# A change to a kernel

A Trainium2 kernel in Tile. Each change is traced through the code before it is run; then its result is given, and at the end why.

## The inputs

From the reference program:

~~~python
D_MODEL = 2048
BATCH = 1
SEQ = 256
DEPTH = 1
D_MIX = D_MODEL
D_GMLP = D_MIX // 2
GMLP_GROUPS = 8
GMLP_GROUP_DIM = D_GMLP // GMLP_GROUPS
GMLP_CHUNK = 128
D_MLSTM = D_MIX - D_GMLP
MLSTM_HEADS = 4
MLSTM_HEAD_DIM = D_MLSTM // MLSTM_HEADS
MLSTM_CHUNK = 128
CONV_WIDTH = 4
PEER_HEADS = 8
PEER_N_KEYS = 128
PEER_N_EXPERTS = PEER_N_KEYS * PEER_N_KEYS
PEER_QUERY_DIM = 256
PEER_HALF_DIM = PEER_QUERY_DIM // 2
PEER_TOPK = 16
PEER_TOKEN_BLOCK = 128
N_MOD = 6
EPS = 1e-6
IN_COLS = 2 * D_GMLP + 4 * D_MLSTM + 2 * MLSTM_HEADS
IN_SPLITS = (D_GMLP, 2 * D_GMLP, 2 * D_GMLP + 2 * D_MLSTM,
             2 * D_GMLP + 3 * D_MLSTM, 2 * D_GMLP + 4 * D_MLSTM)
kernel_name = "hybrid_gmlp_mlstm_peer_block"
_drawn_inputs = setup_inputs
def setup_inputs(seed: int = 0) -> dict:
    key = jax.random.key(seed)
    ks = jax.random.split(key, 24)
    nrm = jax.random.normal
    D, H, dh = D_MODEL, MLSTM_HEADS, MLSTM_HEAD_DIM
    b_gates = jnp.concatenate(
        [0.1 * nrm(ks[6], (DEPTH, H)),
         jnp.linspace(3.0, 6.0, H)[None, :] + 0.1 * nrm(ks[7], (DEPTH, H))], axis=-1)
    return {
        "x": nrm(ks[0], (BATCH, SEQ, D)),
        "c": nrm(ks[1], (BATCH, D)),
        "ada_w": nrm(ks[2], (DEPTH, D, N_MOD * D)) * (0.5 * D ** -0.5),
        "ada_b": 0.02 * nrm(ks[3], (DEPTH, N_MOD * D)),
        "norm_mix_g": 1.0 + 0.02 * nrm(ks[4], (DEPTH, D)),
        "w_in": nrm(ks[5], (DEPTH, D, IN_COLS)) * D ** -0.5,
        "b_gates": b_gates,
        "conv_w": nrm(ks[8], (DEPTH, CONV_WIDTH, 2 * D_MLSTM)) * CONV_WIDTH ** -0.5,
        "conv_b": 0.02 * nrm(ks[9], (DEPTH, 2 * D_MLSTM)),
        "gmlp_norm_g": 1.0 + 0.02 * nrm(ks[10], (DEPTH, GMLP_GROUPS, GMLP_GROUP_DIM)),
        "gmlp_w_spatial": nrm(ks[11], (DEPTH, GMLP_GROUPS, GMLP_CHUNK, GMLP_CHUNK)) * (0.5 * GMLP_CHUNK ** -0.5),
        "gmlp_b_spatial": 1.0 + 0.02 * nrm(ks[12], (DEPTH, GMLP_GROUPS, GMLP_CHUNK)),
        "mlstm_norm_g": 1.0 + 0.02 * nrm(ks[13], (DEPTH, H, dh)),
        "w_out": nrm(ks[14], (DEPTH, D_MIX, D)) * D_MIX ** -0.5,
        "norm_ffn_g": 1.0 + 0.02 * nrm(ks[15], (DEPTH, D)),
        "peer_w_query": nrm(ks[16], (DEPTH, D, PEER_HEADS * PEER_QUERY_DIM)) * D ** -0.5,
        "peer_sub_keys_1": nrm(ks[17], (DEPTH, PEER_N_KEYS, PEER_HALF_DIM)) * PEER_HALF_DIM ** -0.5,
        "peer_sub_keys_2": nrm(ks[18], (DEPTH, PEER_N_KEYS, PEER_HALF_DIM)) * PEER_HALF_DIM ** -0.5,
        "peer_expert_down": nrm(ks[19], (DEPTH, PEER_N_EXPERTS, D)) * D ** -0.5,
        "peer_expert_up": nrm(ks[20], (DEPTH, PEER_N_EXPERTS, D)) * PEER_HEADS ** -0.5,
        "final_norm_g": 1.0 + 0.02 * nrm(ks[21], (D,)),
    }
def setup_inputs(seed=0):
    import zlib
    import numpy as np
    out = dict(_drawn_inputs(seed))
    spreads = {}
    factors = {'ada_b': 2.924,
     'norm_mix_g': 8.0,
     'conv_b': 200.0,
     'gmlp_norm_g': 64.0,
     'gmlp_b_spatial': 24.904,
     'mlstm_norm_g': 200.0,
     'norm_ffn_g': 50.392,
     'final_norm_g': 7.368,
     'conv_w': 8.0}
    for name, (base, spread) in spreads.items():
        noise = np.random.default_rng([zlib.crc32(name.encode()), seed]).standard_normal(out[name].shape)
        drawn = base * np.exp(spread * noise) if base else spread * noise
        out[name] = __import__('jax').numpy.asarray(drawn.astype(out[name].dtype))
    for name, factor in factors.items():
        out[name] = (out[name] * factor).astype(out[name].dtype)
    return out
~~~

## The kernel

This version passes the check below. Parts that the changes do not touch are left out, as marked.

~~~python
from contextlib import ExitStack
import concourse.bass as bass
import concourse.tile as tile
from concourse import mybir
from concourse.masks import make_identity
from concourse._compat import with_exitstack
F32 = mybir.dt.float32
F32R = mybir.dt.float32r
BF16 = mybir.dt.bfloat16
U32 = mybir.dt.uint32
I32 = mybir.dt.int32
AF = mybir.ActivationFunctionType
ALU = mybir.AluOpType
AX = mybir.AxisListType
PSUM = bass.MemoryType.PSUM
DRAM = bass.MemoryType.DRAM
P = 128
D = 2048
KT = D // P
T = 256
EPS = 1e-6
NE = 128
NS_E = NE - 1
TOPK = 16
NEG = -3.0e38
BIG = 3.0e4
N_NATIVE_O = 0
BG_RATE = 2.48
TCH = 64
GP = 8
NR, NA, NS, NW = 5, 4, 3, 3
# ... lines 32 to 37 stand in the diff
HP2 = 200
@with_exitstack
def block_kernel(ctx: ExitStack, tc: tile.TileContext, I: dict, out: bass.AP):
    nc = tc.nc
    cst = ctx.enter_context(tc.tile_pool(name="cst", bufs=1))
    dr = ctx.enter_context(tc.tile_pool(name="dr", bufs=1, space=DRAM))
    wp = ctx.enter_context(tc.tile_pool(name="wp", bufs=2))
    psp = ctx.enter_context(tc.tile_pool(name="psp", bufs=8, space=PSUM))
    agD = dr.tile([NS_E * P + 1, 2 * T], F32, name="agD")
    agV = agD[0 : NS_E * P, :].rearrange("(i p) c -> p i c", p=P)
    x1D = dr.tile([2, P, D], F32, name="x1D")
    gfD = dr.tile([1, D], F32, name="gfD")
    def bank(name):
        return psp.tile([P, 512], F32, tag="bank", name=name)
    mm = nc.tensor.matmul
    cT = cst.tile([P, KT], F32, name="cT")
    nc.sync.dma_start(cT, I["cT"])
    xp_cm = tc.tile_pool(name="xp", bufs=1, side="right")
    xp = xp_cm.__enter__()
    xT = xp.tile([P, KT, T], F32, name="xT")
    nc.scalar.dma_start(xT, I["xT"])
    adaB = cst.tile([P, 96], F32, name="adaB")
    nc.scalar.dma_start(adaB, I["adaB"])
    gmixT = cst.tile([P, KT], F32, name="gmixT")
    nc.scalar.dma_start(gmixT, I["gmixT"])
    gffnT = cst.tile([P, KT], F32, name="gffnT")
    nc.scalar.dma_start(gffnT, I["gffnT"])
    ident = cst.tile([P, P], F32, name="ident")
    make_identity(nc, ident)
    ones = cst.tile([P, P], F32, name="ones")
    nc.gpsimd.memset(ones, 1.0)
    junk = cst.tile([P, 1], F32, name="junk")
    epst = cst.tile([P, 1], F32, name="epst")
    nc.gpsimd.memset(epst, EPS)
    sT = cst.tile([P, KT], F32, name="sT")
    nc.scalar.activation(sT, cT, AF.Silu)
    shiftM = cst.tile([P, KT], F32, name="shiftM")
    gsM = cst.tile([P, KT], F32, name="gsM")
    gateM = cst.tile([P, KT], F32, name="gateM")
    shiftF = cst.tile([P, KT], F32, name="shiftF")
    gsF = cst.tile([P, KT], F32, name="gsF")
# ... lines 79 to 120 left out
    def load_split(src, slots=None):
        raw = load_raw(src)
        Hs, Ls = [], []
        for q in range(2):
# ... lines 125 to 130 left out
            with tc.high_priority(offset=HP):
                nc.scalar.activation(H, r, AF.Copy)
                last_l[0] = nc.vector.tensor_tensor(L, r, H.bitcast(F32), op=ALU.subtract).ins
            Hs.append(H)
            Ls.append(L)
        return Hs, Ls
    def gemm_t(src, hT, name, order=tuple(range(KT))):
# ... lines 138 to 140 left out
        for q in range(2):
            for n in range(8 * q, 8 * q + 8):
                ks = slice((n % 8) * P, (n % 8 + 1) * P)
                for x in range(2):
                    mm(o, H[q][:, ks], hT[:, order[n], x, :], start=(n == 0 and x == 0), stop=False)
            for n in range(8 * q, 8 * q + 8):
                ks = slice((n % 8) * P, (n % 8 + 1) * P)
                mm(o, L[q][:, ks], hT[:, order[n], 0, :], start=False, stop=(n == KT - 1))
        return ps
    def half_w(banks, Hs, Ls, hT, q):
        for k in range(8 * q, 8 * q + 8):
            ks = slice((k % 8) * P, (k % 8 + 1) * P)
# ... lines 153 to 157 left out
        for k in range(8 * q, 8 * q + 8):
            ks = slice((k % 8) * P, (k % 8 + 1) * P)
# ... lines 160 to 167 left out
    def join(dst, ps):
        nc.scalar.activation(dst, ps[:, T:], AF.Copy)
        nc.vector.tensor_tensor(dst, ps[:, :T], dst, op=ALU.add)
    def rstd_bcast(ps, tmp_pool, name):
        sd = tmp_pool.tile([P, T], F32, tag="rstd", name=name + "_sd")
        nc.scalar.activation(sd, ps[:, :T], AF.Sqrt, bias=epst, scale=1.0 / D)
        r = tmp_pool.tile([P, T], F32, tag="rstd", name=name)
        nc.vector.reciprocal(r, sd)
        return r
    def emit_h(hT, k, xhat, h32, gs, shift):
        nc.scalar.activation(h32, xhat, AF.Identity, scale=gs[:, k : k + 1], bias=shift[:, k : k + 1])
        nc.scalar.activation(hT[:, k, 0, :], h32, AF.Copy)
        nc.vector.tensor_tensor(hT[:, k, 1, :], h32, hT[:, k, 0, :].bitcast(F32), op=ALU.subtract)
# ... lines 181 to 186 left out
    for q in range(4):
        sq = pa.tile([P, 1536], F32, tag="w3", name="sq")[:, :1024].rearrange("p (a b) -> p a b", a=4)
        nc.scalar.activation(sq, xT[:, 4 * q : 4 * q + 4, :], AF.Square)
        for j in range(4):
            mm(ps_n[:, :T], ones, sq[:, j, :], start=(q == 0 and j == 0), stop=(q == 3 and j == 3))
# ... lines 192 to 196 left out
        for tt in range(2):
# ... lines 198 to 257 left out
    for i in range(2):
        pd = mx.tile([P, T + 3], F32, name=f"pad{i}")
        nc.gpsimd.memset(pd[:, 0:3], 0.0)
        pads.append(pd)
# ... lines 262 to 279 left out
    vn = my.tile([P, 2, D], F32, tag="vn", name="vn")
    for tt in range(2):
        for c in range(2):
            nc.scalar.activation(vn[:, tt, c * 512 : (c + 1) * 512], ps_v[tt][c], AF.Gelu)
        nc.scalar.activation(vn[:, tt, 1024:1536], ps_v[tt][2], AF.Copy)
# ... lines 285 to 287 left out
    nc.scalar.activation(ipre, ps_g[0:4, :T], AF.Identity, bias=bgt[0:4])
    fpre = rows("fpre")
    nc.scalar.activation(fpre, ps_g[32:36, :T], AF.Identity, bias=bgt[32:36])
    ra = rows("ra")
    nc.scalar.activation(ra, fpre, AF.Abs)
    nc.scalar.activation(ra, ra, AF.Exp, scale=-1.0)
    nc.scalar.activation(ra, ra, AF.Ln, bias=one4[:, 0:1])
    lf = fpre
    nc.vector.scalar_tensor_tensor(lf, fpre, 0.0, ra, op0=ALU.min, op1=ALU.subtract)
# ... lines 297 to 299 left out
    nc.vector.tensor_tensor(gr, ipre, Bc, op=ALU.subtract)
# ... lines 301 to 304 left out
    nc.scalar.activation(flr, flr, AF.Exp, scale=-1.0)
    ps_v1 = [bank("ps_v1a"), bank("ps_v1b")]
    for q in range(4):
        H, L = load_split(I["w_v1"][q])
        for j in range(4):
            k = 4 * q + j
            h_, l_ = (m[j // 2][:, (j % 2) * 512 : (j % 2 + 1) * 512] for m in (H, L))
            for tt in range(2):
                ts_ = slice(tt * P, (tt + 1) * P)
# ... lines 314 to 317 left out
    for tt in range(2):
        nc.scalar.activation(vn[:, tt, 1536:2048], ps_v1[tt], AF.Copy)
# ... lines 320 to 325 left out
    for h in range(4):
# ... lines 327 to 329 left out
        nc.vector.scalar_tensor_tensor(e[:, :T], psM[:, :T], gcol[:, h : h + 1], bigm, op0=ALU.subtract, op1=ALU.max)
        nc.vector.scalar_tensor_tensor(
            e[:, T:384], psM[:, P:T], gcol[:, 4 + h : 5 + h], bigm[:, :P], op0=ALU.subtract, op1=ALU.max
        )
        nc.scalar.activation(e, e, AF.Exp, scale=-1.0)
        E.append(e)
    for tt in range(2):
        vg = vn[:, tt, 0:1024]
        sq = mx.tile([P, 4, T], F32, tag="sq", bufs=1, name="sqv")
        nc.scalar.activation(sq.rearrange("p a b -> p (a b)"), vg, AF.Square)
        st = mx.tile([P, 8], F32, tag="vst", bufs=4, name="vst")
        nc.vector.tensor_reduce(
            st, sq.rearrange("p a b -> p (a b)").rearrange("p (g c) -> p g c", g=8), axis=AX.X, op=ALU.add
        )
        sd = mx.tile([P, 8], F32, tag="vst", bufs=4, name="vsd")
        nc.scalar.activation(sd, st, AF.Sqrt, bias=epst, scale=1.0 / P)
        rv = mx.tile([P, 8], F32, tag="vst", bufs=4, name="vrv")
        nc.vector.reciprocal(rv, sd)
# ... lines 348 to 366 left out
    def conv_tile(ct, ps):
        pd = pads[ct % 2]
        nc.scalar.activation(pd[:, 3 : T + 3], ps[:, :T], AF.Copy)
        a = mx.tile([P, T], F32, tag="cacc", bufs=2, name="cacc")
        nc.scalar.activation(a, ps[:, :T], AF.Identity, scale=convw[:, ct, 3:4], bias=convb[:, ct : ct + 1])
# ... lines 372 to 379 left out
    def head_(h):
# ... lines 381 to 388 left out
        for ec in range(2):
            vs = slice(1024 + h * 256 + ec * P, 1024 + h * 256 + (ec + 1) * P)
# ... lines 391 to 394 left out
        nc.scalar.activation(qk[:, 2 * h : 2 * h + 2, :].rearrange("p a b -> p (a b)"), pN, AF.Copy)
        sq = mx.tile([P, 4, T], F32, tag="sq", bufs=1, name="sqn").rearrange("p a b -> p (a b)")[:, 0:512]
        nc.scalar.activation(sq, pN, AF.Square)
        for ec in range(2):
            mm(
                ps_ss[0:4, 0:T], selc[:, h, :], sq[:, ec * T : (ec + 1) * T],
# ... lines 401 to 410 left out
    def mlstm_rows():
# ... lines 412 to 415 left out
        nc.vector.reciprocal(rec, dn)
# ... lines 417 to 419 left out
        nc.scalar.activation(r2, r2, AF.Sqrt, bias=epst[0:4], scale=1.0 / 256)
        rs = ipre
        nc.vector.reciprocal(rs, r2)
# ... lines 423 to 443 left out
        for tt in range(2):
# ... lines 445 to 465 left out
    for k in list(range(8, 16)) + list(range(8)):
        src = uT[:, k, :] if k < 8 else oT[:, k - 8, :]
        nc.scalar.activation(yT[:, k, 0, :], src, AF.Copy)
        nc.vector.tensor_tensor(yT[:, k, 1, :], src, yT[:, k, 0, :].bitcast(F32), op=ALU.subtract)
    sqa = mx.tile([P, T], F32, name="sqa")
    korder = list(range(8, 16)) + list(range(8))
    for ct in range(KT):
# ... lines 473 to 475 left out
            nc.vector.scalar_tensor_tensor(xk, o, gateM[:, ct : ct + 1], xk, op0=ALU.mult, op1=ALU.add)
        s = mx.tile([P, T], F32, tag="cacc", bufs=2, name="sqx")
        nc.scalar.activation(s, xk, AF.Square)
        if ct == 0:
            nc.vector.tensor_copy(sqa, s)
        elif ct < KT - 1:
            nc.vector.tensor_tensor(sqa, sqa, s, op=ALU.add)
        ada_step(R_W)
        if ct == 12:
            nc.scalar.activation(junk, sqa[:, 0:1], AF.Sqrt)
    ada_step(99.0)
    assert not ada_bg
    ps_n2 = bank("ps_n2")
    mm(ps_n2[:, :T], ones, sqa, start=True, stop=False)
    mm(ps_n2[:, :T], ones, s, start=False, stop=True)
    rstd2 = rstd_bcast(ps_n2, wp, "rstd_f")
    hF = hp.tile([P, KT, 2, T], F32R, tag="hT", name="hT_f")
    k = 0
    for n in (1, 1, 2, 2, 2, 4, 4):
        xh = wp.tile([P, 4, T], F32, tag="acc", name="xh")
        nc.vector.tensor_tensor(
            xh[:, :n, :], xT[:, k : k + n, :], rstd2.unsqueeze(1).to_broadcast([P, n, T]), op=ALU.mult
        )
        for i in range(n):
            a_ = dict(scale=gsF[:, k + i : k + i + 1], bias=shiftF[:, k + i : k + i + 1])
            if k + i < 2:
                nc.scalar.activation(hF[:, k + i, 0, :], xh[:, i, :], AF.Identity, **a_)
                nc.vector.tensor_scalar(xh[:, i, :], xh[:, i, :], a_["scale"], a_["bias"], op0=ALU.mult, op1=ALU.add)
            else:
                nc.scalar.activation(xh[:, i, :], xh[:, i, :], AF.Identity, **a_)
        if k >= 2:
            if HSPLIT[k]:
                nc.vector.tensor_copy(hF[:, k : k + n, 0, :], xh[:, :n, :])
            else:
                nc.scalar.activation(hF[:, k : k + n, 0, :], xh[:, :n, :], AF.Copy)
        nc.vector.tensor_tensor(
            hF[:, k : k + n, 1, :], xh[:, :n, :], hF[:, k : k + n, 0, :].bitcast(F32), op=ALU.subtract
        )
        k += n
    my_cm.__exit__(None, None, None)
    mx_cm.__exit__(None, None, None)
# ... lines 517 to 523 stand in the diff
    k1 = ex.tile([P, P], F32, name="k1")
    nc.gpsimd.dma_start(k1, I["k1T"])
    k2 = ex.tile([P, P], F32, name="k2")
    nc.gpsimd.dma_start(k2, I["k2T"])
    iota16 = ex.tile([P, TOPK], F32, name="iota16")
    nc.gpsimd.iota(iota16, pattern=[[1, TOPK]], base=0, channel_multiplier=0, allow_small_or_imprecise_dtypes=True)
    iota2 = ex.tile([P, P, 2], BF16, name="iota2")
    nc.gpsimd.iota(iota2, pattern=[[1, P], [0, 2]], base=0, channel_multiplier=0, allow_small_or_imprecise_dtypes=True)
    i1s = [ex.tile([P, P], F32, name=f"i1s{tt}") for tt in range(2)]
    i2s = [ex.tile([P, P], F32, name=f"i2s{tt}") for tt in range(2)]
    tvs = [ex.tile([P, 8, TOPK], F32, name=f"tvs{tt}") for tt in range(2)]
    sc = []
    def q_copy(ps):
        qs = ex.tile([P, T], F32, tag="qs", bufs=4, name="qs")
        join(qs, ps)
        return qs
    def scores(q1, q2):
        ps = bank("ps_sc")
        for tt in range(2):
            for s, (q, kk) in enumerate(((q1, k1), (q2, k2))):
                mm(ps[:, (2 * tt + s) * P : (2 * tt + s + 1) * P], q[:, tt * P : (tt + 1) * P], kk, start=True, stop=True)
        t = ex.tile([P, 4, P], F32, tag="sc", bufs=8, name="sc")
        nc.scalar.activation(t.rearrange("p a b -> p (a b)"), ps, AF.Copy)
        sc.append(t)
    def top16(vals, idx, src, n):
        nc.vector.max(vals[:, 0:8], src)
        nc.vector.max_index(idx[:, 0:8], vals[:, 0:8], src)
        s2 = ex.tile([P, 256], F32, tag="mr", bufs=2, name="mr")[:, :n]
        nc.vector.match_replace(s2, vals[:, 0:8], src, NEG)
        nc.vector.max(vals[:, 8:16], s2)
        nc.vector.max_index(idx[:, 8:16], vals[:, 8:16], s2)
    st_ = {}
    def topk_a(tt, h):
        v = ex.tile([P, 2, TOPK], F32, tag="tv", bufs=2, name="tv")
        ix = ex.tile([P, 2, TOPK], U32, tag="tix", bufs=2, name="tix")
        for s in range(2):
            top16(v[:, s, :], ix[:, s, :], sc[h][:, 2 * tt + s, :], P)
        ixf = ex.tile([P, 2, TOPK], F32, tag="tixf", bufs=2, name="tixf")
        nc.vector.tensor_copy(ixf, ix)
        st_[(tt, h)] = (v, ixf)
    def topk_b(tt, h):
# ... lines 565 to 577 left out
        for s, dst in ((0, i1s[tt]), (1, i2s[tt])):
# ... lines 579 to 584 left out
            nc.vector.tensor_reduce(dst[:, h * TOPK : (h + 1) * TOPK], oh, axis=AX.X, op=ALU.add)
    gT_ = {}
    def softmax(tt):
        tv = tvs[tt]
        g = ex.tile([P, 8, TOPK], F32, tag="gate", bufs=2, name="gate")
        nc.vector.tensor_tensor(g, tv, tv[:, :, 0:1].to_broadcast([P, 8, TOPK]), op=ALU.subtract)
        nc.scalar.activation(g, g, AF.Exp)
        sm = ex.tile([P, 8], F32, tag="gsm", bufs=2, name="gsm")
        nc.vector.tensor_reduce(sm, g, axis=AX.X, op=ALU.add)
        rc = ex.tile([P, 8], F32, tag="gsm", bufs=2, name="grc")
        nc.vector.reciprocal(rc, sm)
# ... lines 596 to 606 left out
        nc.vector.tensor_tensor(r, r, g3[:, 0, :], op=ALU.subtract)
        nc.vector.tensor_copy(g3[:, 1, :], r)
        nc.vector.tensor_tensor(r, r, g3[:, 1, :], op=ALU.subtract)
# ... lines 610 to 614 left out
    def gate_unit(u):
        tt, t0 = divmod(u * 8, P)
# ... lines 617 to 621 left out
        for s in range(2):
            o = ex.tile([P, 4, P, 2], BF16, tag=f"oh{s}", bufs=2, name=f"oh{s}")
            nc.vector.tensor_tensor(o, io, bc(it[:, s, :]), op=ALU.is_equal)
            oh.append(o)
        oa = []
        for j in range(3):
            o = ex.tile([P, 4, P, 2], BF16, tag=f"oa{j}", bufs=2, name=f"oa{j}")
            nc.vector.tensor_tensor(o, oh[0], bc(g3[:, j, :]), op=ALU.mult)
            oa.append(o)
        ch, q = divmod(u, TCH // 8)
        if not gp_cm:
            gp_cm.append(tc.tile_pool(name="gp", bufs=1, side="right", reuse_waits="tile"))
            gp_cm.append(gp_cm[0].__enter__())
# ... lines 635 to 637 left out
    def gate_products(gc, q, oh, oa):
        for half in range(2):
# ... lines 640 to 648 left out
            nc.scalar.activation(
                gc[:, :, o0 : o0 + 4].rearrange("p i t -> p t i"), ps.rearrange("p (t i) -> p t i", t=4), AF.Copy
            )
    def gate_store(ch, part):
# ... lines 653 to 655 left out
        if part == GP - 1:
            nc.scalar.activation(
                gl[:, ch * TCH : (ch + 1) * TCH], gch[ch][:, P - 1 : P, :].rearrange("p a t -> p (a t)"), AF.Copy
            )
    def gate_mask(ch, part, n):
        tt = ch * TCH // P
        w = P // n
        sl = slice(part * w, part * w + w)
        g = gch[ch][:, sl, :]
        if ch * TCH % P == 0:
            nc.vector.tensor_reduce(mk[tt][:, sl], g, axis=AX.X, op=ALU.max)
        else:
            m = ex.tile([P, w], F32, tag="mr", bufs=2, name="mkp")
            nc.vector.tensor_reduce(m, g, axis=AX.X, op=ALU.max)
# ... lines 670 to 672 left out
    ls = {}
# ... lines 674 to 676 left out
    V = nc.vector
    def list_a():
        m0, m1, mB, used = lt("la", 4)
        mA, mC, one, tri = lt("lb", 4)
        sA, sB, sC, w = lt("lc", 4)
        nc.gpsimd.memset(one, 1.0)
# ... lines 683 to 686 left out
        V.tensor_scalar(m0, mk[0], 0.0, None, op0=ALU.is_gt)
        V.tensor_scalar(m1, mk[1], 0.0, None, op0=ALU.is_gt)
        V.tensor_tensor(mB, m0, m1, op=ALU.mult)
        V.tensor_tensor(mA, m0, mB, op=ALU.subtract)
        V.tensor_tensor(mC, m1, mB, op=ALU.subtract)
        V.tensor_tensor(used, m0, mC, op=ALU.add)
        tot = ex.tile([P, 4], F32, tag="lt0", name="tot")
        for k, (a, b) in enumerate(((sA, mA), (sB, mB), (sC, mC))):
            V.tensor_tensor_scan(a, one, b, 0.0, op0=ALU.mult, op1=ALU.add)
# ... lines 696 to 698 left out
        mm(ps[:, 3:6], one, tot[:, 0:3], start=True, stop=True)
        c = ex.tile([P, 8], F32, tag="lt1", name="cnts")
        V.tensor_copy(c[:, 0:6], ps[:, 0:6])
        pA, pB, pC, nA, nB, nC = (c[:, i : i + 1] for i in range(6))
        d = ex.tile([P, 16], F32, tag="lt2", name="dcol")
        du = ex.tile([P, 4], U32, tag="lt3", name="dcolu")
        V.tensor_tensor(d[:, 3:4], nA, nB, op=ALU.add)
        V.tensor_scalar(d[:, 1:2], d[:, 3:4], nC, 127.0, op0=ALU.add, op1=ALU.add)
        V.tensor_copy(d[:, 0:1], nA)
        V.tensor_copy(d[:, 2:3], nC)
        V.tensor_copy(du[:, 0:3], d[:, 0:3])
        V.tensor_scalar(du[:, 0:3], du[:, 0:3], 7, None, op0=ALU.logical_shift_right)
        kk = ex.tile([P, 4], F32, tag="lt4", name="kcol")
        V.tensor_copy(kk[:, 0:3], du[:, 0:3])
        kA, kN, kC = (kk[:, i : i + 1] for i in range(3))
        V.tensor_scalar(d[:, 4:7], kk[:, 0:3], 128.0, None, op0=ALU.mult)
        tA, tC = d[:, 4:5], d[:, 6:7]
        tAC, kAC, kB, dA, dC, oB, oC = (d[:, i : i + 1] for i in range(7, 14))
        V.tensor_tensor(tAC, tA, tC, op=ALU.add)
        V.tensor_tensor(kAC, kA, kC, op=ALU.add)
        V.tensor_tensor(kB, kN, kAC, op=ALU.subtract)
        V.tensor_tensor(dA, nB, tC, op=ALU.add)
        V.tensor_tensor(dC, d[:, 3:4], tA, op=ALU.subtract)
        V.tensor_tensor(oB, pB, tAC, op=ALU.add)
        V.tensor_tensor(oC, pC, tA, op=ALU.add)
        V.tensor_scalar(sA, sA, pA, None, op0=ALU.add)
        V.tensor_scalar(w, sA, tA, dA, op0=ALU.is_gt, op1=ALU.mult)
        V.tensor_tensor(sA, sA, w, op=ALU.add)
        V.tensor_tensor(sA, sA, mA, op=ALU.mult)
        V.tensor_scalar(sC, sC, oC, None, op0=ALU.add)
        V.tensor_scalar(w, sC, tAC, dC, op0=ALU.is_gt, op1=ALU.mult)
        V.tensor_tensor(sC, sC, w, op=ALU.add)
        V.tensor_tensor(sC, sC, mC, op=ALU.mult)
        V.scalar_tensor_tensor(sB, sB, oB, mB, op0=ALU.add, op1=ALU.mult)
        V.tensor_tensor(sA, sA, sC, op=ALU.add)
        V.tensor_tensor(sA, sA, sB, op=ALU.add)
        V.tensor_scalar(w, used, -float(NE * P + 1), float(NE * P), op0=ALU.mult, op1=ALU.add)
        V.tensor_tensor(sA, sA, w, op=ALU.add)
        pu = ex.tile([P, 3, P], U32, tag="sc", bufs=8, name="posu")
        V.tensor_copy(pu[:, 0, :], sA)
        V.tensor_scalar(pu[:, 1, :], pu[:, 0, :], 127, None, op0=ALU.bitwise_and)
# ... lines 740 to 755 stand in the diff
        V.tensor_scalar(cmp_, srow, d[:, 1:2], d[:, 0:1], op0=ALU.mult, op1=ALU.is_gt)
        V.tensor_scalar(cmp_, cmp_, d[:, 2:3], None, op0=ALU.mult)
        ps = bank("ps_sl")
        mm(ps[:, 0 : P + 1], ls["one"], cmp_, start=True, stop=True)
        nb = ex.tile([P, P + 1], F32, tag="mr", bufs=2, name="nb")
        V.tensor_copy(nb, ps[:, 0 : P + 1])
        isB, ac, idb, f0 = lt("ld", 4)
        V.tensor_tensor(isB, nb[:, 1:], nb[:, :P], op=ALU.subtract)
        V.tensor_tensor(ac, srow[:, :P], nb[:, :P], op=ALU.subtract)
        V.tensor_scalar(idb, nb[:, :P], kAC, None, op0=ALU.add)
        V.tensor_tensor(idb, idb, ac, op=ALU.subtract)
        V.tensor_tensor(idb, idb, isB, op=ALU.mult)
        V.tensor_tensor(idb, idb, ac, op=ALU.add)
        cb = ex.tile([P, P, 2], BF16, name="colblk")
        V.tensor_copy(cb, idb.unsqueeze(2).to_broadcast([P, P, 2]))
        V.tensor_scalar(f0, ac, kA, 1.0, op0=ALU.is_ge, op1=ALU.add)
        V.tensor_scalar(idb, f0, -1.0, 3.0, op0=ALU.mult, op1=ALU.add)
        V.tensor_tensor(idb, idb, isB, op=ALU.mult)
# ... lines 774 to 779 stand in the diff
    def list_c(c):
        lh, cb, v1, pcol = (ls[n] for n in ("lh", "cb", "v1", "pcol"))
        t0 = 8 * c
        def bc(ap):
            return ap[:, t0 : t0 + 8].rearrange("p (a b) -> p a b", b=2).unsqueeze(2).to_broadcast([P, 4, P, 2])
        io = iota2.unsqueeze(1).to_broadcast([P, 4, P, 2])
        lo = ex.tile([P, 4, P, 2], BF16, tag="oh0", bufs=2, name="llo")
        V.tensor_tensor(lo, io, bc(lh[:, 0, :]), op=ALU.is_equal)
        hi = ex.tile([P, 4, P, 2], BF16, tag="oh1", bufs=2, name="lhi")
        V.tensor_tensor(hi, cb.unsqueeze(1).to_broadcast([P, 4, P, 2]), bc(lh[:, 1, :]), op=ALU.is_equal)
        hv = ex.tile([P, 4, P, 2], BF16, tag="oa0", bufs=2, name="lhv")
        V.tensor_tensor(hv, hi, bc(v1), op=ALU.mult)
        lv = ex.tile([P, 4, P, 2], BF16, tag="oa1", bufs=2, name="llv")
        V.tensor_scalar(lv, lo, pcol[:, 0:1], None, op0=ALU.mult)
        return lambda: list_products(c, lo, lv, hi, hv)
    def list_products(c, lo, lv, hi, hv):
        ps = ls["ps"]
        for t in range(8):
            a, b = t // 2, t % 2
            first, last = c == 0 and t == 0, c == 15 and t == 7
            mm(ps[:, 0:P], lo[:, a, :, b], hv[:, a, :, b], start=first, stop=last, skip_group_check=True)
            mm(ps[:, P : 2 * P], lv[:, a, :, b], hi[:, a, :, b], start=False, stop=last, skip_group_check=True)
    def list_d():
        ps = ls["ps"]
        v, pad, vi, vg = lt("le", 4)
        V.tensor_scalar(vi, ps[:, 0:P], 128.0, -128.0, op0=ALU.mult, op1=ALU.add)
        V.tensor_tensor(v, vi, ps[:, P : 2 * P], op=ALU.add)
        V.tensor_scalar(pad, ps[:, 0:P], 0.0, float(NS_E * P + P), op0=ALU.is_equal, op1=ALU.mult)
        V.tensor_tensor(vg, v, pad, op=ALU.add)
        V.tensor_scalar(v, v, 0.0, None, op0=ALU.max)
        V.tensor_copy(idxU, v)
        V.tensor_copy(idxG, vg)
    def x1_nat(tt):
        xn = wp.tile([P, 2048], F32, tag="araw", bufs=2, name="xn")
        for q in range(4):
            ps = bank("ps_x1")
            for j in range(4):
                nc.tensor.transpose(ps[:, j * P : (j + 1) * P], xT[:, 4 * q + j, tt * P : (tt + 1) * P], ident)
            nc.scalar.activation(xn[:, q * 512 : (q + 1) * 512], ps, AF.Copy)
        nc.scalar.dma_start(x1D[tt], xn)
    ada_f = [Ada(I["ada_gf"][b], 8, 1024, lambda acc, b=b: gate_f(b, acc)) for b in range(2)]
# ... lines 821 to 841 left out
    def adas(b):
        return [(0, 2.4, lambda: ada_f[b].piece()) for _ in range(8)]
    def mixed(work, pieces):
        o, n = [], 0
        for i, w in enumerate(work):
            o.append(w)
            while n < len(pieces) and n < (i + 1) * len(pieces) // len(work):
                o.append(pieces[n])
# ... lines 850 to 878 left out
    def background(step):
# ... lines 880 to 882 left out
        while bgi < len(bg) and bg[bgi][0] < step and spent < BG_RATE * step:
            spent += bg[bgi][1]
            with tc.issue_after(last_l[0]):
# ... lines 886 to 889 left out
                if late and r:
                    rest.append(r)
            bgi += 1
    step = 0
    for h in range(8):
        if h == 0:
            pq = [bank("ps_q0"), bank("ps_q1")]
            w2 = [load_raw(I["w_q"][i]) for i in range(2)]
            for half in range(2):
                Hs, Ls = [], []
                for i in range(2):
# ... lines 901 to 903 left out
                    nc.scalar.activation(H, r, AF.Copy)
                    nc.vector.tensor_tensor(L, r, H.bitcast(F32), op=ALU.subtract)
                    Hs.append(H)
                    Ls.append(L)
                half_w(pq, Hs, Ls, hF, half)
            qq = [q_copy(p) for p in pq]
            step += 1
        else:
            qq = []
            for i in range(2):
                qq.append(q_copy(gemm_2(I["w_q"][2 * h + i], hF, "ps_q")))
                if i == 0:
                    background(step)
                    step += 1
        scores(*qq)
        background(step)
        step += 1
    R = {}
    def gather(out_, tab, idx, b):
        return nc.gpsimd.indirect_dma_start(
            out_, None, tab, bass.IndirectOffsetOnAxis(ap=idx[:, b : b + 1], axis=0)
        )
    def open_up():
        gp_cm[0].__exit__(None, None, None)
        ex_cm.__exit__(None, None, None)
        up = R["up"] = ctx.enter_context(tc.tile_pool(name="up", bufs=1, reuse_waits="tile"))
        R["raw"] = [wp.tile([P, 2048], F32, tag="araw", bufs=2, name="uraw") for _ in range(2)]
        R["ag"] = [up.tile([P, 2 * T], F32, name=f"agr{i}") for i in range(NA)]
        R["H"] = [up.tile([P, 2048], F32R, name=f"uH{i}") for i in range(NS)]
        R["L"] = [up.tile([P, 2048], F32R, name=f"uL{i}") for i in range(NS)]
        R["WH"] = [up.tile([P, T], F32R, name=f"uWH{i}") for i in range(NW)]
        R["WL"] = [up.tile([P, T], F32R, name=f"uWL{i}") for i in range(NW)]
        R["z"] = up.tile([P, P], BF16, name="zst")
        R["zm"] = up.tile([P, 512], BF16, name="zmv")
        nc.gpsimd.memset(R["z"], 0.0)
        nc.gpsimd.memset(R["zm"], 0.0)
        for b in range(2):
            gather(R["raw"][b], I["up"], idxU, b)
    def split(b, eng_h, eng_l):
        H, L, raw = R["H"][b % NS], R["L"][b % NS], R["raw"][b % NR]
        out_ = []
        for q in range(2):
            c = slice(1024 * q, 1024 * q + 1024)
            out_.append((eng_h.activation(H[:, c], raw[:, c], AF.Copy), None))
            out_[-1] = (out_[-1][0], eng_l.tensor_tensor(L[:, c], raw[:, c], H[:, c].bitcast(F32), op=ALU.subtract))
        return out_
    actg = None
    done_at = NE
    for j in range(NE):
        ps = gemm_2(I["down"][j], hF, "ps_z")
        if j % AB == 0:
            actg = ag.tile([P, AB, T], F32, tag="actg", bufs=2, name="actg")
# ... lines 956 to 958 left out
        if j < NE - AB and j % AB == AB - 1:
            nc.scalar.dma_start(agV[:, j - AB + 1 : j + 1, 0:T], actg)
        elif NE - AB <= j < NE - 1:
            nc.scalar.dma_start(agV[:, j : j + 1, 0:T], actg[:, j % AB : j % AB + 1, :])
        background(step)
        step += 1
        if bgi == len(bg) and not rest and not R:
            print("background done at", j)
            done_at = j
            open_up()
        if done_at < j and j - done_at in (3, 4):
            split(j - done_at - 3, nc.scalar, nc.vector)
    assert R and done_at + 4 < NE
    up = R["up"]
    dH, dL = load_split(I["up"][NE * P - P : NE * P, :])
    da = up.tile([P, T], F32, name="dact")
    dWH = up.tile([P, T], F32R, name="dWH")
    dWL = up.tile([P, T], F32R, name="dWL")
    with tc.high_priority(offset=HP2):
        nc.vector.tensor_tensor(da, actg[:, (NE - 1) % AB, :], gl, op=ALU.mult)
        nc.scalar.activation(dWH, da, AF.Copy)
        nc.vector.tensor_tensor(dWL, da, dWH.bitcast(F32), op=ALU.subtract)
    ps_y = [[bank(f"ps_y{tt}{c}") for c in range(4)] for tt in range(2)]
    for tt in range(2):
        ts_ = slice(tt * P, (tt + 1) * P)
        for c in range(4):
            cs = slice(512 * (c % 2), 512 * (c % 2) + 512)
            for n, (x, y) in enumerate(((dWH, dH), (dWH, dL), (dWL, dH))):
                mm(ps_y[tt][c], x[:, ts_], y[c // 2][:, cs], start=(n == 0), stop=(n == 2), skip_group_check=True)
    R["raw"] += [wp.tile([P, 2048], F32, tag="raw", bufs=3, name="uraw") for _ in range(3)]
    for b in range(2, PRR):
        gather(R["raw"][b], I["up"], idxU, b)
    for b in range(PRE):
        gather(R["ag"][b], agD, idxG, b)
    for b in range(2):
        a = R["ag"][b]
        nc.vector.tensor_tensor(a[:, 0:T], a[:, 0:T], a[:, T:], op=ALU.mult)
        nc.scalar.activation(R["WH"][b], a[:, 0:T], AF.Copy)
        nc.vector.tensor_tensor(R["WL"][b], a[:, 0:T], R["WH"][b].bitcast(F32), op=ALU.subtract)
    big = hp.tile([P, 8192], F32, tag="hT", name="tailbuf")
    x1n = big[:, 0 : 2 * D].rearrange("p (a d) -> p a d", a=2)
# ... lines 1000 to 1010 stand in the diff
            e.reg_load(rs, flg[0:1, lo : lo + n])
            return rs, [e.snap(r, min_val=0, max_val=P) for r in rs]
        def blocks(e, first, body):
            _, (n,) = load_regs(e, P, 1, "n")
            with ExitStack() as es:
                for b in range(first, NE):
                    es.enter_context(e.If(n > b))
                    body(b)
        with nc.Block() as block:
            @block.gpsimd
            def _(g):
                def body(b):
                    if b >= PRR:
                        if b - NR >= S0:
                            g.wait_ge(s_l, 2 * (b - NR - S0 + 1))
                        gather(R["raw"][b % NR], I["up"], idxU, b).then_inc(s_raw[b % NR], 16)
                    if b - NA >= S0:
                        g.wait_ge(s_wl, b - NA - S0 + 1)
                    gather(R["ag"][b % NA], agD, idxG, b).then_inc(s_ag[b % NA], 16)
                blocks(g, PRE, body)
            @block.sync
            def _(e):
                _, (n,) = load_regs(e, P, 1, "n")
                with e.If(n > TL):
                    e.wait_ge(s_pe, TL)
                e.dma_start(x1n, x1D.rearrange("a p d -> p a d")).then_inc(s_tl, 16)
                e.dma_start(gfb, gfD.to_broadcast([P, D])).then_inc(s_tl, 16)
                e.dma_start(fgb, I["fg"].to_broadcast([P, D])).then_inc(s_tl, 16)
            def nth(b, ring, pre):
                return len([x for x in range(pre, b + 1) if x % ring == b % ring])
            @block.scalar
            def _(a):
                def body(b):
                    if b >= PRR:
                        a.wait_ge(s_raw[b % NR], 16 * nth(b, NR, PRR))
                    if b - NS >= 0:
                        a.wait_ge(s_pe, b - NS + 1)
                    H, raw = R["H"][b % NS], R["raw"][b % NR]
                    for q in range(2):
                        c = slice(1024 * q, 1024 * q + 1024)
                        a.activation(H[:, c], raw[:, c], AF.Copy).then_inc(s_h, 1)
# ... lines 1052 to 1057 stand in the diff
                    if b >= PRE:
                        v.wait_ge(s_ag[b % NA], 16 * nth(b, NA, PRE))
                    g = R["ag"][b % NA]
                    v.tensor_tensor(g[:, 0:T], g[:, 0:T], g[:, T:], op=ALU.mult).then_inc(s_m, 1)
                    H, L, raw = R["H"][b % NS], R["L"][b % NS], R["raw"][b % NR]
                    for q in range(2):
                        c = slice(1024 * q, 1024 * q + 1024)
                        v.wait_ge(s_h, 2 * (b - S0) + q + 1)
                        v.tensor_tensor(L[:, c], raw[:, c], H[:, c].bitcast(F32), op=ALU.subtract).then_inc(s_l, 1)
                    v.wait_ge(s_wh, b - S0 + 1)
# ... lines 1068 to 1075 stand in the diff
                st = {}
                def prods(b, tt):
                    ts_ = slice(tt * P, (tt + 1) * P)
                    wh, wl = R["WH"][b % NW][:, ts_], R["WL"][b % NW][:, ts_]
                    H, L = R["H"][b % NS], R["L"][b % NS]
                    m_ = None
                    for c in range(4):
                        cs = slice(512 * c, 512 * c + 512)
                        for x, y in ((wh, H), (wh, L), (wl, H)):
                            m_ = t.matmul(ps_y[tt][c], x, y[:, cs], start=False, stop=False, skip_group_check=True)
                    return m_
                def body(b):
                    if b % GR == 0:
                        for r in st.get("rs", ()):
                            t.free_register(r)
                        st["rs"], st["f"] = load_regs(t, b, GR, f"f{b}")
                    f = st["f"][b % GR]
                    if b >= S0:
                        t.wait_ge(s_wl, b - S0 + 1)
                    with t.If(f != 2):
                        prods(b, 0)
                    with t.If(f >= 2):
                        prods(b, 1).then_inc(s_pe, 1)
                    with t.Else():
                        t.matmul(
# ... lines 1101 to 1133 stand in the diff
    def cols(v):
        return np.ascontiguousarray(v.reshape(-1, P).T)
    def ctiles(w):
        n = w.shape[1] // P
        return np.ascontiguousarray(w.reshape(KT, P, n, P).transpose(2, 1, 0, 3)).reshape(n, P, KT * P)
    aw, ab = a["ada_w"][0], a["ada_b"][0]
    def ada(groups):
        o = []
        for g in groups:
            w = np.concatenate([aw[:, s:e] for s, e in g], axis=1)
            o.append(w.reshape(KT, P, w.shape[1]).transpose(1, 0, 2))
        return np.ascontiguousarray(np.stack(o))
    def adab(groups):
        return [ab[s:e] for g in groups for s, e in g]
    sm = [[(256 * b, 256 * b + 256), (D + 256 * b, D + 256 * b + 256)] for b in range(8)]
    gm = [[(2 * D + 1024 * b, 2 * D + 1024 * b + 1024)] for b in range(2)]
    sf = [[(3 * D + 512 * b, 3 * D + 512 * b + 512), (4 * D + 512 * b, 4 * D + 512 * b + 512)] for b in range(4)]
    gf = [[(5 * D + 1024 * b, 5 * D + 1024 * b + 1024)] for b in range(2)]
    w = a["w_in"][0]
    gates = np.zeros((D, 36), np.float32)
    gates[:, 0:4] = w[:, 6144:6148]
    gates[:, 32:36] = w[:, 6148:6152]
    bg = np.zeros((36, 1), np.float32)
    bg[0:4, 0] = a["b_gates"][0, 0:4]
    bg[32:36, 0] = a["b_gates"][0, 4:8]
    wv = np.concatenate([w[:, 1024:2048], w[:, 4096:5120]], axis=1).reshape(KT, P, 2048)
    w_ct = np.concatenate([w[:, 2048:4096], w[:, 5120:6144], w[:, 0:1024]], axis=1)
    sel = np.zeros((4, 4, P), np.float32)
    selc = np.zeros((P, 4, 4), np.float32)
    for h in range(4):
        sel[h, h, :] = 1.0
        selc[:, h, h] = 1.0
    c_ = np.ascontiguousarray
    return {
        "cT": cols(a["c"][0]),
        "xT": c_(a["x"][0].T.reshape(KT, P, T).transpose(1, 0, 2)),
        "adaB": cols(np.concatenate(adab(sm) + adab(gm) + adab(sf) + adab(gf))),
        "ada_bf": c_(ab[5 * D :].reshape(1, D)),
        "gmixT": cols(a["norm_mix_g"][0]),
        "gffnT": cols(a["norm_ffn_g"][0]),
        "ada_sm": ada(sm),
# ... lines 1175 to 1194 left out
        "down": c_(a["peer_expert_down"][0].reshape(NE, P, KT, P).transpose(0, 3, 2, 1)).reshape(NE, P, KT * P),
        "up": c_(a["peer_expert_up"][0]),
        "fg": c_(a["final_norm_g"].reshape(1, D)),
    }
def kernel(**inputs):
# ... lines 1200 to 1206 left out
    o = nc.dram_tensor("out", (T, D), F32, kind="ExternalOutput").ap()
# ... lines 1208 to 1210 left out
    return r.results[0]["out"].reshape(1, T, D)
~~~

## The check

Each version is built for the chip and then run in the instruction-level simulator with its race detector on. The run must end, and the outputs must be finite and agree with the reference within bounds. A version can fail by a data race, a semaphore race, a deadlock, NaN or inf, wrong values, a read of memory that it has not written, or a refusal by the build. The simulator fills memory that was never written with NaN and refuses most reads of bytes that still belong to an earlier tile. Tile gives a tile its slot at its first write; tiles of one tag take their slots in the order in which the code first writes them, while other ready work may be reordered; a deadlock over slots is found when the kernel is built. The race detector takes semaphore waits and drains, with what follows from them, as order. Queue order serves between TensorE's matmuls and transposes, except in the row-tile case below; on another engine it does not order a compute instruction's write after an earlier compute instruction's read, whatever the distance. It also counts as data races, when nothing orders them, two engines on one PSUM bank and 32-partition quadrant, reads included; two matmuls from different row tiles of one tiling mode into one bank and quadrant; and two Pool instructions in which different Q7 cores both read or both write the same 16 partitions, the cores being counted from each operand's start partition. A wait on an engine's compute instruction covers its earlier compute instructions. Most reads of SBUF or PSUM bytes last written under another tensor's name are refused, padding included.

## Change 1, to the kernel above

~~~diff
--- before.py
+++ after.py
@@ -32,6 +32,7 @@
 PRE, PRR = 3, 5
 AB = 4
 TL = 12
+ZL = 3
 HP = 100
 HSPLIT = {2: 0, 4: 1, 6: 0, 8: 1, 12: 0}
 R_V, R_O, R_Q, R_U, R_W = 1.0, 1.0, 1.0, 0.5, 1.0
@@ -517,7 +518,7 @@
     ag = ctx.enter_context(tc.tile_pool(name="ag", bufs=2, reuse_waits="tile"))
     idxU = ag.tile([P, P], U32, bufs=1, name="idxU")
     idxG = ag.tile([P, P], U32, bufs=1, name="idxG")
-    flg = ag.tile([1, P + 1], I32, bufs=1, name="flg")
+    flg = ag.tile([1, P + 2], I32, bufs=1, name="flg")
     gl = wp.tile([P, T], F32, tag="rstd", name="gl")
     ex_cm = tc.tile_pool(name="ex", bufs=1, reuse_waits="tile")
     ex = ex_cm.__enter__()
@@ -740,16 +741,18 @@
         V.tensor_scalar(pu[:, 2, :], pu[:, 0, :], 7, None, op0=ALU.logical_shift_right)
         lh = ex.tile([P, 2, P], BF16, tag="it", bufs=2, name="lohi")
         V.tensor_copy(lh, pu[:, 1:3, :])
-        ls.update(lh=lh, one=one, kA=kA, kN=kN, kAC=kAC, kB=kB)
+        ls.update(lh=lh, one=one, kA=kA, kN=kN, kC=kC, kAC=kAC, kB=kB)
     def list_b():
-        kA, kN, kAC, kB = (ls[n] for n in ("kA", "kN", "kAC", "kB"))
+        kA, kN, kC, kAC, kB = (ls[n] for n in ("kA", "kN", "kC", "kAC", "kB"))
         srow = ex.tile([P, P + 1], F32, tag="cand", bufs=2, name="srow")
         nc.gpsimd.iota(srow, pattern=[[1, P + 1]], base=0, channel_multiplier=0, allow_small_or_imprecise_dtypes=True)
         pcol = ex.tile([P, 2], F32, tag="lt5", name="pcol")
         nc.gpsimd.iota(pcol[:, 0:1], pattern=[[0, 1]], base=0, channel_multiplier=1, allow_small_or_imprecise_dtypes=True)
         d = ex.tile([P, 4], F32, tag="lt6", name="dd")
+        V.tensor_scalar(d[:, 3:4], kC, float(ZL), None, op0=ALU.min)
+        V.tensor_tensor(d[:, 3:4], kN, d[:, 3:4], op=ALU.subtract)
         V.tensor_scalar(d[:, 0:1], pcol[:, 0:1], 2.0, 1.0, op0=ALU.mult, op1=ALU.add)
-        V.tensor_tensor(d[:, 0:1], d[:, 0:1], kN, op=ALU.mult)
+        V.tensor_tensor(d[:, 0:1], d[:, 0:1], d[:, 3:4], op=ALU.mult)
         V.tensor_scalar(d[:, 1:2], kB, 2.0, None, op0=ALU.mult)
         V.tensor_tensor(d[:, 2:3], pcol[:, 0:1], kB, op=ALU.is_lt)
         cmp_ = ex.tile([P, P + 1], F32, tag="mr", bufs=2, name="cmp")
@@ -774,6 +777,7 @@
         V.tensor_tensor(f0, f0, idb, op=ALU.add)
         V.tensor_copy(flg[:, 0:P], f0[0:1, :])
         V.tensor_copy(flg[:, P : P + 1], kN[0:1, :])
+        V.tensor_copy(flg[:, P + 1 : P + 2], d[0:1, 3:4])
         v1 = ex.tile([P, P], BF16, name="v1")
         nc.gpsimd.iota(v1, pattern=[[1, P]], base=1, channel_multiplier=0, allow_small_or_imprecise_dtypes=True)
         ls.update(cb=cb, v1=v1, pcol=pcol, ps=bank("ps_idx"))
@@ -1000,11 +1004,24 @@
     gfb = big[:, 2 * D : 3 * D]
     fgb = big[:, 3 * D : 4 * D]
     nc.scalar.activation(junk, epst, AF.Sqrt)
+    def tail_tiles():
+        yt = [up.tile([P, 512], F32, tag="yt", bufs=8, name="yt") for _ in range(4)]
+        c = up.tile([P, 8], F32, tag="tcol", bufs=2, name="tcol")
+        return yt, c[:, 0:4], c[:, 4:5], c[:, 5:6], c[:, 6:7]
+    def norm_in(v, tt, c, t):
+        cs = slice(c * 512, (c + 1) * 512)
+        x = x1n[:, tt, cs]
+        v.tensor_tensor(t, ps_y[tt][c], gfb[:, cs], op=ALU.mult)
+        r = v.tensor_tensor(x, x, t, op=ALU.add)
+        v.tensor_tensor(t, x, fgb[:, cs], op=ALU.mult)
+        return x, r
+    yt0, ssq0, s10, sd0, rr0 = tail_tiles()
+    ysq = up.tile([P, 512], F32, name="ysq")
     with tc.tile_critical():
         s_raw = [nc.alloc_semaphore(f"s_raw{i}") for i in range(NR)]
         s_ag = [nc.alloc_semaphore(f"s_ag{i}") for i in range(NA)]
         s_h, s_l, s_m, s_wh, s_wl, s_pe = (nc.alloc_semaphore(n) for n in ("s_h", "s_l", "s_m", "s_wh", "s_wl", "s_pe"))
-        s_tl = nc.alloc_semaphore("s_tl")
+        s_tl, s_x, s_q = (nc.alloc_semaphore(n) for n in ("s_tl", "s_x", "s_q"))
         S0 = 2
         def load_regs(e, lo, n, tag):
             rs = [e.alloc_register(f"r{tag}_{i}") for i in range(n)]
@@ -1052,6 +1069,16 @@
                     a.wait_ge(s_m, b - S0 + 1)
                     a.activation(R["WH"][b % NW], R["ag"][b % NA][:, 0:T], AF.Copy).then_inc(s_wh, 1)
                 blocks(a, S0, body)
+                for c in range(4):
+                    a.wait_ge(s_x, c + 1)
+                    a.activation(
+                        ysq, x1n[:, 0, c * 512 : (c + 1) * 512], AF.Square, accum_out=ssq0[:, c : c + 1]
+                    ).then_inc(s_q, 1)
+                a.wait_ge(s_x, 5)
+                a.activation(sd0, s10, AF.Sqrt, bias=epst, scale=1.0 / D).then_inc(s_q, 1)
+                a.wait_ge(s_x, 6)
+                for c in range(4):
+                    a.activation(yt0[c], yt0[c], AF.Copy, scale=rr0)
             @block.vector
             def _(v):
                 def body(b):
@@ -1068,8 +1095,25 @@
                     v.tensor_tensor(
                         R["WL"][b % NW], g[:, 0:T], R["WH"][b % NW].bitcast(F32), op=ALU.subtract
                     ).then_inc(s_wl, 1)
+                _, (z,) = load_regs(v, P + 1, 1, "z")
                 blocks(v, S0, body)
+                def first_done(lo, hi):
+                    if hi - lo > 1:
+                        mid = (lo + hi) // 2
+                        with v.If(z < mid):
+                            first_done(lo, mid)
+                        with v.Else():
+                            first_done(mid, hi)
+                    elif lo:
+                        v.wait_ge(s_pe, lo)
+                first_done(0, NE + 1)
                 v.wait_ge(s_tl, 48)
+                for c in range(4):
+                    norm_in(v, 0, c, yt0[c])[1].then_inc(s_x, 1)
+                v.wait_ge(s_q, 4)
+                v.tensor_reduce(s10, ssq0, axis=AX.X, op=ALU.add).then_inc(s_x, 1)
+                v.wait_ge(s_q, 5)
+                v.reciprocal(rr0, sd0).then_inc(s_x, 1)
             @block.tensor
             def _(t):
                 GR = 8
@@ -1101,33 +1145,22 @@
                             ps_y[1][0][:, 0:2], R["z"], R["zm"][:, 0:2], start=False, stop=False, skip_group_check=True
                         ).then_inc(s_pe, 1)
                 blocks(t, 0, body)
-        nc.clear_and_free_semaphores([*s_raw, *s_ag, s_tl, s_h, s_l, s_m, s_wh, s_wl, s_pe])
-    for tt in range(2):
-        ssq = up.tile([P, 4], F32, tag="ssq", bufs=2, name="ssq")
-        outs = []
-        for c in range(4):
-            cs = slice(c * 512, (c + 1) * 512)
-            t = up.tile([P, 512], F32, tag="yt", bufs=8, name="yt")
-            nc.vector.tensor_tensor(t, ps_y[tt][c], gfb[:, cs], op=ALU.mult)
-            x = x1n[:, tt, cs]
-            nc.vector.tensor_tensor(x, x, t, op=ALU.add)
-            sq = up.tile([P, 512], F32, tag="ysq", bufs=1, name="ysq")
-            nc.scalar.activation(sq, x, AF.Square, accum_out=ssq[:, c : c + 1])
-            nc.vector.tensor_tensor(t, x, fgb[:, cs], op=ALU.mult)
-            outs.append(t)
-        s1 = up.tile([P, 1], F32, tag="s1", bufs=2, name="s1")
-        nc.vector.tensor_reduce(s1, ssq, axis=AX.X, op=ALU.add)
-        sd = up.tile([P, 1], F32, tag="sd", bufs=2, name="sd")
-        nc.scalar.activation(sd, s1, AF.Sqrt, bias=epst, scale=1.0 / D)
-        rr = up.tile([P, 1], F32, tag="rr", bufs=2, name="rr")
-        nc.vector.reciprocal(rr, sd)
-        for c in range(4):
-            cs = slice(c * 512, (c + 1) * 512)
-            if tt == 1 and c % 2 == 0:
-                nc.vector.tensor_scalar(outs[c], outs[c], rr, None, op0=ALU.mult)
-            else:
-                nc.scalar.activation(outs[c], outs[c], AF.Copy, scale=rr)
-            nc.sync.dma_start(out[tt * P : (tt + 1) * P, cs], outs[c])
+        nc.clear_and_free_semaphores([*s_raw, *s_ag, s_tl, s_x, s_q, s_h, s_l, s_m, s_wh, s_wl, s_pe])
+    for c in range(4):
+        nc.sync.dma_start(out[0:P, c * 512 : (c + 1) * 512], yt0[c])
+    yt1, ssq1, s11, sd1, rr1 = tail_tiles()
+    for c in range(4):
+        x, _ = norm_in(nc.vector, 1, c, yt1[c])
+        nc.scalar.activation(ysq, x, AF.Square, accum_out=ssq1[:, c : c + 1])
+    nc.vector.tensor_reduce(s11, ssq1, axis=AX.X, op=ALU.add)
+    nc.scalar.activation(sd1, s11, AF.Sqrt, bias=epst, scale=1.0 / D)
+    nc.vector.reciprocal(rr1, sd1)
+    for c in range(4):
+        if c % 2 == 0:
+            nc.vector.tensor_scalar(yt1[c], yt1[c], rr1, None, op0=ALU.mult)
+        else:
+            nc.scalar.activation(yt1[c], yt1[c], AF.Copy, scale=rr1)
+        nc.sync.dma_start(out[P : 2 * P, c * 512 : (c + 1) * 512], yt1[c])
 def pack(inp):
     import numpy as np
     a = {k: np.asarray(v) for k, v in inp.items()}
~~~

### Trace

1. The hunks, in order.
- `ZL = 3`: a new constant.
- `flg` grows to `[1, P + 2]` I32.
- `list_a` passes `kC` through `ls`.
- `list_b` writes `d[:, 3:4] = kN - min(kC, ZL)` and uses it in place of `kN` in `d[:, 0:1]`.
- `flg[:, P+1 : P+2]` receives `d[0:1, 3:4]`, called z below.
- `tail_tiles`, `norm_in`, `yt0`, `tcol` slices and `ysq` are created before the critical section; semaphores `s_x`, `s_q` are added.
- Scalar block: four `Square` into `ysq` with `accum_out`, a `Sqrt`, four scalings of `yt0`.
- Vector block: loads z, `first_done` waits on `s_pe`, then `norm_in` for tt 0, reduce, reciprocal.
- The old tail loop is replaced by stores of `yt0` and a Tile-scheduled tail for tt 1.

2. `d[:, 3:4]`. `d` is `[P, 4]`, so column 3 is in bounds. It is written by the `min`, rewritten by the subtract, and read afterwards, all outside `tile_critical`, where Tile places the waits. `kC` is column 2 of `kk`, written by `V.tensor_copy(kk[:, 0:3], du[:, 0:3])`. `flg[0:1, 129:130]` is written before the section and fits the new shape. No unwritten read arises here.

3. Does the new placement put the last both-halves block below z? Partition p < kB contributes 1 at slot s when `2*kB*s > (2p+1)*z`. Take kN = 100, kB = 40, kC = 30, so z = 97. For p = 39 the test is 80s > 7663, first true at s = 96, so `isB` is set at slot 95, which is below 97. Slots 96 to 99 then take the non-B blocks with the highest `ac`, which are C blocks, flag 2 by `f0 = (ac >= kA) + 1`. The C blocks come last among non-B and at least min(kC, 3) exist, so slots z to kN−1 have flag 2. The spacing z/kB is at least 1 because z ≥ kA + kB, so B slots stay distinct. The tensor block skips `prods(b, 0)` under `t.If(f != 2)` for those slots.

4. `first_done`. The bisection over [0, 129) ends at lo = z: for z = 97, mid runs 64, 96, 112, 104, 100, 98, 97 and the leaf is (97, 98), giving `v.wait_ge(s_pe, 97)`. Each tensor body increments `s_pe` once, by `prods(b, 1)` or the dummy matmul, so the count reaches n = kN ≥ z. The wait covers all tt 0 matmuls of blocks 0 to z−1. Remaining TensorE writes go to `ps_y[1][*]`, separate banks from `ps_y[0][c]`. No bank conflict, no hang.

5. Counts on `s_x` and `s_q`. Vector raises `s_x` four times in `norm_in`, once on the reduce (5), once on the reciprocal (6). Scalar waits 1 to 4, 5, 6. Scalar raises `s_q` four times on the squares and once on the `Sqrt`; vector waits 4, then 5. Each semaphore has one incrementing engine, in sequence, and every wait is reachable. `s_tl` at 48 needs all three DMAs, so `x1n`, `gfb` and `fgb` have landed. The final waits `s_x >= 6` and `s_q >= 5` consume the last increments before the clear.

6. `norm_in` inside the critical section, c = 0, t = `yt0[0]`, on VectorE:
- I1 `v.tensor_tensor(t, ps_y[tt][c], gfb[:, cs], op=ALU.mult)` writes t.
- I2 `r = v.tensor_tensor(x, x, t, op=ALU.add)` reads t, reads and writes x.
- I3 `v.tensor_tensor(t, x, fgb[:, cs], op=ALU.mult)` reads x, writes t.
Before the change these three lines stood under Tile, which supplied the waits. They now run in the hand-synchronised block. The only semaphore action is `.then_inc(s_x, 1)` on I2, and only ScalarE waits on `s_x`. VectorE executes no wait between I1, I2 and I3.

7. Is I2's read of t ordered after I1's write? The Trainium skill, "VectorE: DVE Perf Modes", states that the per-op drain does not make a same-engine read-after-write safe, and that a following op was measured reading stale tail columns of what the previous op wrote. The existing vector body shows the contrast: the write of `g[:, 0:T]` raises `s_m`, ScalarE waits on `s_m` and raises `s_wh`, and VectorE waits on `s_wh` before reading `g` again. `norm_in` has no such chain. I1 to I2 on t and I2 to I3 on x are both back-to-back read-after-write pairs without a wait.

8. Is I3's write of t ordered after I2's read? The check states that on an engine other than TensorE queue order does not order a write after an earlier read, whatever the distance. I2 reads all 512 columns of `yt0[0]` and I3 writes the same bytes. The waits preceding on VectorE, `s_pe` and `s_tl`, lie before I1; the next, `v.wait_ge(s_q, 4)`, lies after all four I3. Nothing sits between the two. This code is outside any `If`, so it runs for every value of n and z. This is a data race on `yt0[0]`, repeated for c = 1, 2, 3.

9. ScalarE neighbours. The four squares write `ysq` one after another; their waits are on `s_x`, raised by VectorE, which has not waited on `s_q` at that point, so the write-after-write on `ysq` rests on queue order alone. This comes after step 8 in time. Square c reads x after `s_x >= c + 1`, raised by I2, and I3 only reads x, so that pair is closed.

10. The remainder. The reduce reads `ssq0` after `s_q >= 4`; `Sqrt` reads `s10` after `s_x >= 5`; the reciprocal reads `sd0` after `s_q >= 5`. The scalings of `yt0[c]` follow `s_x >= 6`, a wait on the reciprocal, which covers the earlier I3 writes. Column 7 of `tcol` is never read. Tag `yt` has 8 slots for 4 + 4 tiles and `tcol` 2 for 2. The `yt` and `ysq` sizes equal the old ones, 16 KiB and 2 KiB per partition; the total cannot be formed from the printed lines. Each `tensor_tensor` takes at most one PSUM input, and all SBUF inputs start at partition 0. The tt 1 tail is under Tile.

11. Weighing. The list arithmetic, the `s_pe` wait and the semaphore counts close. A build refusal over registers or space is not shown by the printed lines. The unsynchronised I1, I2, I3 sequence on `yt0[0]` and `x1n[:, 0, 0:512]` is reached on every schedule, and the write of t after its read falls directly under the stated rule. The `ysq` rewrites rank second. The forecast is a data race in `norm_in` for tt 0, c = 0.

Verdict before the run: it fails with a data race (chance of passing: 10 in 100).

### Result

The version failed with a data race.

~~~text
RaceCondition: Single-core race (core 0)
READ(yt_13890) without proper synchronization with prior op WRITE(yt_13890) which is DVE instruction #2209, but this READ is only synchronized with DVE instructions through #2205.
Prior Instruction I-18839 : DVE TensorTensor wait:S[s_tl]>=48 out=[dt.float32@yt_13890_set:[[512, 128], [1, 512]]] in=[dt.float32@ps_y00_13829_set:[[512, 128], [1, 512]], dt.float32@tailbuf_13888_set+4096:[[8192, 128], [1, 512]]] op=AluOpType.mult 
Current Instruction I-18840 : DVE TensorTensor out=[dt.float32@tailbuf_13888_set:[[8192, 128], [1, 512]]] in=[dt.float32@tailbuf_13888_set:[[8192, 128], [1, 512]], dt.float32@yt_13890_set:[[512, 128], [1, 512]]] op=AluOpType.add  update:S[s_x]++1
~~~

## Trying a fix

Steps 6 and 7 found it: I-18839 is I1 writing `yt0[0]` (`yt_13890`), I-18840 is I2 reading it. VectorE is synchronised through #2205 only, before #2209. Own waits must separate I1, I2 and I3; step 9's `ysq` rewrites need one too.

~~~diff
--- before.py
+++ after.py
@@ -1009,9 +1009,15 @@
         c = up.tile([P, 8], F32, tag="tcol", bufs=2, name="tcol")
         return yt, c[:, 0:4], c[:, 4:5], c[:, 5:6], c[:, 6:7]
-    def norm_in(v, tt, c, t):
+    def norm_in(v, tt, c, t, own=False):
         cs = slice(c * 512, (c + 1) * 512)
         x = x1n[:, tt, cs]
-        v.tensor_tensor(t, ps_y[tt][c], gfb[:, cs], op=ALU.mult)
+        m = v.tensor_tensor(t, ps_y[tt][c], gfb[:, cs], op=ALU.mult)
+        if own:
+            m.then_inc(s_t, 1)
+            v.wait_ge(s_t, c + 1)
         r = v.tensor_tensor(x, x, t, op=ALU.add)
+        if own:
+            r.then_inc(s_x, 1)
+            v.wait_ge(s_x, c + 1)
         v.tensor_tensor(t, x, fgb[:, cs], op=ALU.mult)
         return x, r
@@ -1022,5 +1028,5 @@
         s_ag = [nc.alloc_semaphore(f"s_ag{i}") for i in range(NA)]
         s_h, s_l, s_m, s_wh, s_wl, s_pe = (nc.alloc_semaphore(n) for n in ("s_h", "s_l", "s_m", "s_wh", "s_wl", "s_pe"))
-        s_tl, s_x, s_q = (nc.alloc_semaphore(n) for n in ("s_tl", "s_x", "s_q"))
+        s_tl, s_x, s_q, s_t = (nc.alloc_semaphore(n) for n in ("s_tl", "s_x", "s_q", "s_t"))
         S0 = 2
         def load_regs(e, lo, n, tag):
@@ -1072,4 +1078,6 @@
                 for c in range(4):
                     a.wait_ge(s_x, c + 1)
+                    if c:
+                        a.wait_ge(s_q, c)
                     a.activation(
                         ysq, x1n[:, 0, c * 512 : (c + 1) * 512], AF.Square, accum_out=ssq0[:, c : c + 1]
@@ -1110,5 +1118,5 @@
                 v.wait_ge(s_tl, 48)
                 for c in range(4):
-                    norm_in(v, 0, c, yt0[c])[1].then_inc(s_x, 1)
+                    norm_in(v, 0, c, yt0[c], own=True)
                 v.wait_ge(s_q, 4)
                 v.tensor_reduce(s10, ssq0, axis=AX.X, op=ALU.add).then_inc(s_x, 1)
@@ -1146,5 +1154,5 @@
                         ).then_inc(s_pe, 1)
                 blocks(t, 0, body)
-        nc.clear_and_free_semaphores([*s_raw, *s_ag, s_tl, s_x, s_q, s_h, s_l, s_m, s_wh, s_wl, s_pe])
+        nc.clear_and_free_semaphores([*s_raw, *s_ag, s_tl, s_x, s_q, s_t, s_h, s_l, s_m, s_wh, s_wl, s_pe])
     for c in range(4):
         nc.sync.dma_start(out[0:P, c * 512 : (c + 1) * 512], yt0[c])
~~~

`s_t` orders I1 before I2, and VectorE's own wait on `s_x` orders I2 before I3, closing both reads after writes and the rewrite of t. The `s_q` wait orders the `ysq` rewrites. `s_x` still reaches 4, then 5 and 6; `s_q` stays at 5, so no wait starves. The tail for tt 1 is unchanged. One more semaphore is needed. The main remaining risk is an ordering fault at the later block end or in the early read of `ps_y[0]`. Chance of passing: 82 in 100.

The patched version passed the check.

The pass confirms the repair as a whole: with the added waits the detector reports no race, and neither later risk in the forecast showed. The `s_t` wait removes the reported read-after-write, and VectorE's own wait on `s_x` orders I3 after I2. The `s_q` waits concern only the `ysq` rewrites, and no run tested that hunk alone. The patched version was not run on a chip.

## Why change 1 failed

The rule comes from the Trainium skill, "VectorE: DVE Perf Modes": the per-op drain does not make a same-engine read-after-write safe, and the check takes semaphore waits and drains, with what follows from them, as order between the two, not queue order. Before the change these lines ran under Tile, which placed the waits.

Whether a chip would be harmed is not shown: that page reports stale data measured on trn2 where a copy reads only the tail of what the previous VectorE operation wrote, in bf16, while the add reads all 512 columns from the first; this fp32 pair was not run there.

The trace in hindsight. Steps 6 and 7 decided it, and they hold. Step 8 gave its finding to the later I2/I3 write-after-read, and step 11 named the whole sequence; the run stopped on the earlier read-after-write, so the I3 pair was not reported. Step 4's count of `s_pe` and step 7's `s_wh` chain agree with the printed lines. The results settle step 10's space doubt and step 11's register doubt: the build succeeded. No run reported the `ysq` race of step 9; the patched version adds a wait for it, so whether the detector would have flagged it stays open.

To carry over. When a chain of dependent VectorE operations moves from Tile-scheduled code into `tile_critical`, check each pair, adjacent or not, that shares bytes and in which at least one operation writes them. Order it by an increment on the earlier operation, or on a later one of the same engine, with a wait on that engine before the second operation, or by a drain between them; an increment that only another engine waits on orders nothing within the chain, unless that engine raises a semaphore in turn and the first engine waits on it before the consumer, as with `s_m` and `s_wh`.
